# A change to a kernel

A Trainium2 kernel in raw Bass. Each change is traced through the code before it is run; then its result is given, and at the end why.

## The inputs

From the reference program:

~~~python
D_MODEL = 1024
BATCH = 1
SEQ = 512
DEPTH = 2
MIX_WIDTH = D_MODEL
A_WIDTH = MIX_WIDTH // 2
B_WIDTH = MIX_WIDTH - A_WIDTH
A_HEADS = 4
A_V_HEAD = A_WIDTH // A_HEADS
A_QK_HEAD = A_V_HEAD // 2
B_HEAD = 64
B_Q_HEADS = B_WIDTH // B_HEAD
B_KV_HEADS = 2
B_REP = B_Q_HEADS // B_KV_HEADS
GRID_W = 64
ROPE_THETA = 10000.0
NUM_BUCKETS = 32
MAX_DISTANCE = 128
Q_BLOCK = 128
EPS = 1e-6
SPLIT_SIZES = [A_WIDTH, A_WIDTH, A_WIDTH, A_WIDTH,
               B_WIDTH, B_KV_HEADS * B_HEAD, B_KV_HEADS * B_HEAD, B_WIDTH]
IN_COLS = sum(SPLIT_SIZES)
SPLIT_POINTS = [int(v) for v in np.cumsum(SPLIT_SIZES)[:-1]]
N_META = 16
BLOCK = 128
A_HEADS_2 = 8
A_HEAD_DIM = 64
IDX_HEADS = 8
IDX_DIM = 64
TOPK_MAX = 256
N_BUCKETS = 32
B_HEADS = 4
B_QK_DIM = 128
B_V_DIM = 256
ROPE_BASE = 10000.0
C_HEADS = 16
C_HEAD_DIM = 64
D_FF = 2816
CONV_WIDTH = 3
A_Q = A_HEADS_2 * A_HEAD_DIM
A_IQ = IDX_HEADS * IDX_DIM
B_QK = B_HEADS * B_QK_DIM
B_V = B_HEADS * B_V_DIM
EVEN_OUT = A_Q + B_V
def setup_inputs(seed=0):
    out = dict(first_inputs(seed))
    for name, value in second_inputs(seed + 1).items():
        if name != "x":
            out[name + "_2"] = value
    return out
def setup_inputs(seed=0):
    import zlib
    import numpy as np
    out = dict(_drawn_inputs(seed))
    spreads = {}
    factors = {'q_norm_g': 7.156,
     'k_norm_g': 6.982,
     'even_gn_gain_2': 3.692,
     'ffn_conv_b_2': 8.0,
     'rel_bias_2': 3.351}
    for name, (base, spread) in spreads.items():
        noise = np.random.default_rng([zlib.crc32(name.encode()), seed]).standard_normal(out[name].shape)
        drawn = base * np.exp(spread * noise) if base else spread * noise
        out[name] = __import__('jax').numpy.asarray(drawn.astype(out[name].dtype))
    for name, factor in factors.items():
        out[name] = (out[name] * factor).astype(out[name].dtype)
    return out
~~~

## The kernel

This version passes the check below. Parts that the changes do not touch are left out, as marked.

~~~python
import math
from contextlib import ExitStack
import numpy as np
import concourse.bass as bass
from concourse import mybir
F32 = mybir.dt.float32
F32R = mybir.dt.float32r
ACT = mybir.ActivationFunctionType
ALU = mybir.AluOpType
AX = mybir.AxisListType
P = 128
D = 1024
KD = D // P
SEQ = 512
NB1 = SEQ // P
META = 16
TOK = META + SEQ
NB2 = -(-TOK // P)
PAD = NB2 * P
HALF = TOK // 2
# ... lines 21 to 39 left out
FF_HALF = FF_CHUNKS // 2
# ... lines 41 to 44 left out
COUNT_START = 8
PANEL = 2048
class Count:
    def __init__(self, sem):
        self.sem, self.base = sem, COUNT_START
    def at(self, n):
        return self.base + n
# ... lines 52 to 60 left out
    half = BUCKETS // 2
# ... lines 62 to 79 left out
    before = (n[:, None] < n[None, :]).astype(f)
# ... lines 81 to 88 left out
def open_core(nc, ctx, dram):
# ... lines 90 to 96 left out
        return into.enter_context(nc.sbuf_tensor(own(name), shape, dt, side=side))
    def ps(name, shape, into=ctx):
        return into.enter_context(nc.psum_tensor(own(name), shape, F32))
    def count(name):
        counter = Count(ctx.enter_context(nc.semaphore(name)))
        c.counters.append(counter)
        return counter
    c.sb, c.ps, c.count = sb, ps, count
    c.hT = sb("hT", [P, KD, TOK])
    c.square = sb("square", [P, 7, P])
    c.eye, c.may_see, c.rank_mask, c.logit_mask, c.before, c.from_key_on, c.flip = (
        c.square[:, i, :] for i in range(7))
# ... lines 109 to 112 left out
    c.raw = [sb(f"panel_raw{j}", [P, PANEL]) for j in range(2)]
    c.hi = [sb(f"panel_hi{j}", [P, PANEL], F32R) for j in range(2)]
    c.lo = [sb(f"panel_lo{j}", [P, PANEL], F32R) for j in range(2)]
    c.landed = [count(f"panel_landed{j}") for j in range(2)]
    c.hi_made, c.lo_made = count("panel_hi_made"), count("panel_lo_made")
    c.product_ready = count("product_ready")
    c.act_took, c.dve_took = count("act_took_product"), count("dve_took_product")
# ... lines 120 to 139 left out
    c.mixed = count("mixed")
# ... lines 141 to 201 left out
    c.y_hi = count("y_hi")
    c.y_lo = count("y_lo")
# ... lines 204 to 220 left out
        count(name) for name in ("index_keys", "index_added", "rank_step", "bias_next", "bias_rest"))
# ... lines 222 to 225 left out
        count(name) for name in ("tables_landed", "lines_stored", "lines_repeated", "bias_landed"))
    c.line_made, c.line_scaled = count("line_made"), count("line_scaled")
# ... lines 228 to 233 stand in the diff
class Panels:
    def __init__(self, c):
        self.c, self.list, self.landings, self.uses = c, [], [], [0, 0]
    def extend(self, product):
        first = len(self.list)
        for s, seg in enumerate(product.segments):
# ... lines 240 to 246 left out
    def load(self, sp, g):
        if g >= len(self.list):
            return
        product, seg, i, _ = self.list[g]
        if g >= 2:
            sp.wait_ge(self.c.lo_made.sem, COUNT_START + g - 1)
        for out, src in seg.load(panel_view(self.c.raw[g % 2], product), i):
            sp.dma_start(out, src).then_inc(self.c.landed[g % 2].sem, 16)
    def hi(self, act, g):
        if g >= len(self.list):
            return
        c, product = self.c, self.list[g][0]
        used = product.chunks * product.cols
        act.wait_ge(c.landed[g % 2].sem, COUNT_START + self.landings[g])
        if g >= 2:
            act.wait_ge(c.product_ready.sem, COUNT_START + self.list[g - 2][3])
        act.activation(c.hi[g % 2][:, 0:used], c.raw[g % 2][:, 0:used], ACT.Copy).then_inc(c.hi_made.sem, 1)
    def lo(self, dve, g):
        if g >= len(self.list):
            return
        c, product = self.c, self.list[g][0]
        used = product.chunks * product.cols
        dve.wait_ge(c.hi_made.sem, COUNT_START + g + 1)
        dve.tensor_tensor(c.lo[g % 2][:, 0:used], c.raw[g % 2][:, 0:used], c.hi[g % 2][:, 0:used].bitcast(F32),
                          ALU.subtract).then_inc(c.lo_made.sem, 1)
    def split(self, pe, g):
        c, product = self.c, self.list[g][0]
        pe.wait_ge(c.lo_made.sem, COUNT_START + g + 1)
# ... lines 275 to 277 left out
def hold(eng, passed):
    eng.sem_inc(passed.sem, 1)
def stream(c, pe, bank, times, blocks=4):
    for _ in range(times):
        pe.matmul(bank[:, 0:blocks * P], c.eye, c.square[:, 0:blocks, :].rearrange("p a n -> p (a n)"), start=True, stop=True)
class Chain:
    def __init__(self, eng, counter, start=0):
        self.eng, self.counter, self.n = eng, counter, start
    def step(self, ins):
        self.n = self.n + 1
        ins.then_inc(self.counter.sem, 1)
        self.eng.wait_ge(self.counter.sem, self.counter.at(self.n))
def block_starts(tokens):
    return [min(u, tokens - P) for u in range(0, tokens, P)]
def token_split(first):
    return (0, SEQ // 2, SEQ) if first else (0, HALF, TOK)
class Segment:
    def __init__(self, panels, load, tiles, take):
        self.panels, self.load, self.tiles, self.take = panels, load, tiles, take
class Product:
    def __init__(self, c, chunks, cols, segments, dmas=1):
        self.chunks, self.cols, self.segments, self.dmas = chunks, cols, segments, dmas
        self.first = None
def panel_view(slot_tile, product):
    return slot_tile[:, 0:product.chunks * product.cols].rearrange("p (k n) -> p k n", k=product.chunks)
def wide_tile(pe, out, weight, w_hi, w_lo, act_hi, act_lo, chunks, split, before_chunk=None, between=None):
    for k in range(chunks):
        if before_chunk is not None:
            before_chunk(k)
        for x, (w, a) in enumerate(((w_hi, act_hi), (w_hi, act_lo), (w_lo, act_hi))):
            if between is not None:
                between(3 * k + x)
            for b, (u, v) in enumerate(zip(split[:-1], split[1:])):
                to = out[b] if isinstance(out, tuple) else out[:, b, 0:v - u]
# ... lines 312 to 314 left out
def row_tile(pe, out, at, u, v, w_hi, w_lo, act_hi, act_lo, chunks, before_chunk=None, between=None):
# ... lines 316 to 324 left out
def product_stage(c, product, acts, split, ring, solo=False):
    nc, panels = c.nc, c.panels
    act_hi, act_lo = acts
    first = product.first
    n_panels = sum(s.panels for s in product.segments)
    n_tiles = sum(s.panels * len(s.tiles) for s in product.segments)
    tile_0 = panels.tiles_before(first)
    with ExitStack() as stage:
        psum = [c.ps(f"product{r}", [P, 2, 512], stage) for r in range(ring)]
        def take_tiles(who, eng, took, g):
            _, seg, i, _ = panels.list[g]
            at = panels.tiles_before(g) - tile_0
            for j in range(len(seg.tiles)):
                if (who == "dve") if solo else ((at + j) % 2 == (0 if who == "act" else 1)):
                    eng.wait_ge(c.product_ready.sem, COUNT_START + tile_0 + at + j + 1)
                    seg.take(who, eng, i, j, psum[(at + j) % ring]).then_inc(took.sem, 1)
        with nc.Block() as block:
# ... lines 342 to 356 left out
            def _(pe):
                for g in range(first, first + n_panels):
                    _, seg, i, _ = panels.list[g]
                    w_hi, w_lo = panels.split(pe, g)
                    for j, tile in enumerate(seg.tiles):
                        at = panels.tiles_before(g) - tile_0 + j
                        out = psum[at % ring]
                        if solo:
                            pe.wait_ge(c.dve_took.sem, c.dve_took.at(at - ring + 1))
# ... lines 366 to 372 left out
                        done.then_inc(c.product_ready.sem, 1)
# ... lines 374 to 399 left out
def led_product_stage(c, product, src, tokens, gain, split, update=None, side=None, opened=False):
    nc, panels = c.nc, c.panels
    first = product.first
    n_panels = sum(s.panels for s in product.segments)
    tile_0 = panels.tiles_before(first)
# ... lines 405 to 413 left out
    def wait_taken(pe, at):
        took = c.act_took if by_act(at) else c.dve_took
        pe.wait_ge(took.sem, took.at(sum(by_act(n) == by_act(at) for n in range(at + 1))))
    with ExitStack() as stage:
        norm = Rstd(c, stage, lambda k: src[:, k, :], tokens, squares=side.room_for_squares() if side is not None else None, whole=True, spread=wide)
        parts = Parts(c, stage, src, tokens, gain, room=whole)
# ... lines 420 to 422 left out
        sums, columns = (free[:, 0:tokens], free[:, 1016:1024]) if own else (banks[:, 5, :], banks[:, 7, 504:512])
# ... lines 424 to 434 left out
        with nc.Block() as block:
# ... lines 436 to 503 left out
            def _(pe):
# ... lines 505 to 508 left out
                for g in range(first, first + n_panels):
                    _, seg, i, _ = panels.list[g]
                    w_hi, w_lo = panels.split(pe, g)
# ... lines 512 to 564 left out
def out_normed_stage(c, product, acts, split, gain, mix, spread):
    nc, panels = c.nc, c.panels
    act_hi, act_lo = acts
    first, RING = product.first, 3
    n_panels = sum(s.panels for s in product.segments)
    tile_0 = panels.tiles_before(first)
    with ExitStack() as stage:
# ... lines 572 to 574 left out
        with nc.Block() as block:
# ... lines 576 to 598 left out
            def _(pe):
                for k in range(KD):
                    if k % 2 == 0:
                        w_hi, w_lo = panels.split(pe, first + k // 2)
# ... lines 603 to 713 left out
        self.parts = [(u, min(u + 512, table)) for u in range(0, table, 512)]
    def room(self, stage):
        self.rows = self.c.sb(f"rows_{self.hot_name}", [BUCKETS, self.heads], into=stage)
# ... lines 717 to 724 left out
    def slide(self, sp, to, width, landed, heads=None):
        u, v = heads or (0, self.heads)
        rows = bass.AP(self.repeated.tensor, P - 1 + u * self.table, [[self.heads * self.table - 1, P], [self.table, v - u], [1, width]])
# ... lines 728 to 736 left out
def turn_stage(c, src, chunks, tiles, rows_of_last, plain=None, parts=None, scale=None, product=None):
    nc = c.nc
    tokens = (tiles - 1) * P + rows_of_last
# ... lines 740 to 793 left out
        rows = [c.sb(f"out_rows{n}", [P, 512], into=stage) for n in range(UNITS)]
# ... lines 795 to 847 left out
    units = [(h, b) for h in range(A) for b in range(NB1)]
# ... lines 849 to 859 left out
        mixed = [c.ps(f"mixed{j}", [P, 512], stage) for j in range(2)]
# ... lines 861 to 982 left out
    units = [(j, b, m) for j in range(2) for b in range(blocks) for m in range(1 if diff else 2)]
# ... lines 984 to 1005 left out
        mixed = [c.ps(f"mixed{j}", [P, 512], stage) for j in range(2)]
# ... lines 1007 to 1203 left out
def T_tiles():
    return [("T", lambda w, k, u=u: w[:, k, u:u + P]) for u in (0, P)]
# ... lines 1206 to 1209 left out
def columns(weight, start, cols):
    rows = weight.rearrange("(k p) n -> p k n", p=P)
    def load(out, i):
        return [(out, rows[:, :, bass.ds(start + cols * i, cols)])]
    return load
# ... lines 1215 to 1227 left out
    qk_tile, gate_tile, rows = (lambda p, j: cell.qk[:, 2 * p + j, :]), (lambda p, j: cell.gate[:, 2 * p + j, :]), (lambda: cell.rows)
    into = Product(c, KD, 256, [Segment(1, columns(weight_in, 0, 256), T_tiles(), spread_into(qk_tile, SEQ)),
                                Segment(3, columns(weight_in, 2048, 256), N_tiles(NB1), scaled_rows_into(rows, start=BQ)),
                                Segment(3, columns(weight_in, 256, 256), T_tiles(), spread_into(lambda p, j: qk_tile(p + 1, j), SEQ)),
                                Segment(2, columns(weight_in, 2816, 256), T_tiles(), spread_into(gate_tile, SEQ)),
                                Segment(2, columns(weight_in, 1024, 256), N_tiles(NB1), scaled_rows_into(rows, start=AV)),
                                Segment(2, columns(weight_in, 1536, 256), N_tiles(NB1), scaled_rows_into(rows, start=AG, func=ACT.Silu))])
# ... lines 1235 to 1247 left out
        n, half = self.HEADS * B_D, self.HEADS * B_D // 2
        self.qk = cell.rows[:, :, BQ:BQ + n]
        self.squares = [room[:, n * j:n * (j + 1)] for j in range(2)]
        self.parts = [[c.sb(f"rope_part{m}{j}", [P, half], into=stage)[:] for m in range(3)] + [room[:, 2 * n + half * j:2 * n + half * (j + 1)]]
                      for j in range(2)]
# ... lines 1253 to 1256 left out
        self.product = c.sb("lambda_product", [P, A_DQK], into=stage)
# ... lines 1258 to 1341 left out
def heads_stage(c, layer, lam_init, cell, y, y_parts, out, out_product):
    nc = c.nc
    H, PAIRS, HALVES = B_HEADS, B_HEADS // 2, (slice(0, B_D), slice(B_D, P))
# ... lines 1345 to 1348 left out
        slot = [[t[:, SEQ * n:SEQ * (n + 1)] for t in (c.hi[side], c.lo[side]) for n in range(4)]
                for side in (next_panel % 2, 1 - next_panel % 2)]
# ... lines 1351 to 1365 left out
        mixed = [c.ps(f"heads_mixed{j}", [P, SEQ], stage) for j in range(2)]
# ... lines 1367 to 1485 left out
                def out_high(m):
                    act.wait_ge(c.head_out.sem, c.head_out.at(2 * m + 2))
                    act.activation(y_parts[0][:, PAIRS + m, :], out[m % 2], ACT.Copy).then_inc(c.y_hi.sem, 1)
# ... lines 1489 to 1646 left out
                def out_low(m):
                    after_last(c.y_lo, m + 1)
                    pool.wait_ge(c.y_hi.sem, c.y_hi.at(m + 1))
                    pool.tensor_tensor(y_parts[1][:, PAIRS + m, :], out[m % 2], y_parts[0][:, PAIRS + m, :].bitcast(F32),
                                       ALU.subtract).then_inc(c.y_lo.sem, 1)
# ... lines 1652 to 1697 left out
    into, out = products
# ... lines 1699 to 1701 left out
        cell.rows = c.sb("rows", [P, NB1, ROWS1], into=layer_tiles)
# ... lines 1703 to 1710 left out
            y_parts = [c.sb(f"y_{n}", [P, KD, SEQ], F32R, into=stage) for n in ("hi", "lo")]
# ... lines 1712 to 1719 left out
def selected_stage(c, cell, mask, sliding, columns_bias, values, spare):
    nc = c.nc
    H, HALVES, MAX_ROW = A2_HEADS, (slice(0, 64), slice(64, P)), (64, 0)
    mask_of = lambda b: mask[b] if b else c.logit_mask
    with ExitStack() as stage:
        slot = [t[:, PAD * n:PAD * (n + 1)] for t in (*c.hi, *c.lo) for n in range(3)]
# ... lines 1726 to 1738 left out
        mixed = [c.ps(f"selected_mixed{j}", [P, 512], stage) for j in range(2)]
        first = z[:, 1, Stick.BANK:Stick.BANK + META]
# ... lines 1741 to 2050 left out
    nc, panels = c.nc, c.panels
# ... lines 2052 to 2055 left out
    tile_0 = panels.tiles_before(opening)
# ... lines 2057 to 2128 left out
class IndexSide(Side):
# ... lines 2130 to 2132 left out
    HALVES = (slice(0, 64), slice(64, P))
# ... lines 2134 to 2151 left out
        first = self.PER_TILE * (at - self.FIRST_SCORED)
# ... lines 2153 to 2174 left out
        c, last = self.c, seen(NB2 - 1) - (NB2 - 1) * P
# ... lines 2176 to 2187 left out
        at, x, rows = self.place(b), seen(b), self.query[h % 4][:, (b - 1) * P:b * P]
# ... lines 2189 to 2196 left out
        c, rows = self.c, self.HALVES[h % 2]
# ... lines 2198 to 2200 left out
    def relu_units(self, act, at):
        c = self.c
        for n in self.units_of(at):
# ... lines 2204 to 2208 left out
            place = self.place(b)
# ... lines 2210 to 2241 left out
        before = 2 * n * r
# ... lines 2243 to 2271 left out
    def pool(self, pool):
        c = self.c
        last = [c.zeroed, 2]
# ... lines 2275 to 2282 left out
        def query_low(h):
            rows, slot = self.HALVES[h % 2], self.query[h % 4]
# ... lines 2285 to 2313 left out
        heads, half = 2 * R_HEADS, R_DK // 2
        self.c, self.rows = c, rows
        y = shared_first(shared)[1]
        self.parts = [y[:, m, :].rearrange("p (h n) -> p h n", h=heads) for m in range(4)]
# ... lines 2318 to 2337 left out
def retention_stage(c, rows, y):
# ... lines 2339 to 2343 left out
    with ExitStack() as stage:
        slot = [t[:, PAD * n:PAD * (n + 1)] for t in (*c.hi, *c.lo) for n in range(2)]
# ... lines 2346 to 2359 left out
        with nc.Block() as block:
# ... lines 2361 to 2436 left out
            def _(dve):
                def low_part(h, key):
                    dve.wait_ge(c.staged_hi.sem, c.staged_hi.at(2 * h + key + 1))
                    dve.scalar_tensor_tensor(out=low[key][h % 2][:, 0:TOK], in0=turn[:, 0:TOK], scalar=scale[key],
                                             in1=high[key][h % 2][:, 0:TOK].bitcast(F32), op0=ALU.mult,
                                             op1=ALU.subtract).then_inc(c.staged_lo.sem, 1)
# ... lines 2443 to 2502 left out
def add_to_h(c, tiles):
    def take(who, eng, p, j, psum):
        h = two(row_of(c.hT, tiles * p + j))
        return eng.tensor_tensor(h, h, halves(psum, TOK), ALU.add)
    return take
def even_products(c, cell):
    w_in, w_out = c.dram["even_w_in_2"][0], c.dram["even_w_out_2"][0]
# ... lines 2510 to 2532 left out
def even_layer(c, cell, products, shared, update):
    retention, selected, out = products
    split = token_split(False)
    with ExitStack() as layer:
# ... lines 2537 to 2541 left out
        with ExitStack() as half:
            cell.qk = c.sb("qk", [P, 8, TOK], into=half)
            with ExitStack() as attention:
                cell.values = c.sb("values", [P, NB2, 4, 192], into=attention)
                score = [None, *(y[:, b, 0:512] for b in range(1, NB2 - 1)), c.sb("score_last", [P, TOK], into=attention)[:]]
                spare = [y[:, b, 0:512] for b in (0, NB2 - 1)]
# ... lines 2548 to 2555 left out
                selected_stage(c, cell, score, sliding, by_columns, cell.values, spare)
            with ExitStack() as stage:
                parts = [c.sb(f"y_{n}", [P, 12, TOK], F32R, into=stage) for n in ("hi", "lo")]
                joined_product_stage(c, out, cell.qk, y[:, :, 512:1536], parts, split)
def odd_products(c):
    w_in, w_out = c.dram["odd_w_in_2"][0], c.dram["odd_w_out_2"][0]
    segments = []
    for group in range(S_HEADS // 4):
        for third in range(3):
# ... lines 2565 to 2571 stand in the diff
              ((1, P, 400, 512), (0, 0, 32, 912)),
              ((2, 2 * P, 272, 1024), (3, 3 * P, 144, 1296), (4, 4 * P, META, 1440)))
    BANK = 432
# ... lines 2575 to 2577 left out
    def packed(place):
        return place if place < 1024 else place - 1024 + 512 + Stick.BANK
# ... lines 2580 to 2594 left out
def odd_tiles(first):
    tiles, taken = [], {"H": 0, "N": 0}
    for group in range(S_HEADS // 4):
        for third in range(3):
            kind = "N" if third == 2 else "H"
            for m in range(5 if kind == "N" else 4):
                j, half = (m, 0) if kind == "N" else divmod(m, 2)
                tiles.append(OddTile(len(tiles), first + 3 * group + third, m == 0, kind if kind == "N" else "QK"[third], group, j, half,
# ... lines 2603 to 2609 stand in the diff
    starts = block_starts(TOK)
    tiles = odd_tiles(first)
# ... lines 2612 to 2617 stand in the diff
            return None if at is None else tiles[at]
        group, m = divmod(h, GROUP)
        order = (AFTER_FIRST, AFTER_MIX, AFTER_SCORE) if m < GROUP - 1 else (AFTER_FIRST, AFTER_REST, AFTER_MIX, AFTER_SCORE)
        if group + 1 == H // GROUP or slot not in order:
            return None
        return tiles[PER_GROUP * (group + 1) + 3 * m + order.index(slot)]
    with ExitStack() as stage:
        parts = Parts(c, stage, c.hT, TOK, 5)
# ... lines 2626 to 2633 left out
        norm = Rstd(c, stage, lambda k: c.hT[:, k, :], TOK, squares=[soft[:, 0:TOK], soft[:, TOK:2 * TOK]], total=weight[0][:, 0:TOK])
# ... lines 2635 to 2638 left out
        never_last = c.sb("stick_never_last", [P, META], F32R, into=stage)
        allowed = c.sb("stick_allowed", [P, META], into=stage)
        z = [c.ps(f"stick_z{j}", [P, 3, 512], stage) for j in range(2)]
        mixed = c.ps("stick_mixed", [P, 512], stage)
        product = c.ps("product", [P, 512], stage)
# ... lines 2644 to 2649 stand in the diff
            return mixed if tile.n < PER_GROUP and tile.n % 2 else product
        HALVES = (slice(0, 64), slice(64, P))
# ... lines 2652 to 2659 left out
        def wait_tile(eng, tile):
            eng.wait_ge(c.product_ready.sem, COUNT_START + tile_0 + tile.n + 1)
        def rows_of(h):
            return slice(64 * (h % 2), 64 * (h % 2) + 64)
        def y_of(part, h):
            return q[part][rows_of(h), h // 2, META:TOK]
# ... lines 2666 to 2672 stand in the diff
                def take(tile):
                    if tile is None:
# ... lines 2675 to 2686 left out
                def key_high(h):
                    if h >= H:
                        return
                    act.wait_ge(c.qk_taken.sem, c.qk_taken.at(8 * (h // GROUP) + 4 + 2 * ((h // 2) % 2) + 2))
# ... lines 2691 to 2711 left out
                for h in range(-2, H):
                    if h >= 0:
                        last_exp(h, 0)
                    key_high(h + 2)
# ... lines 2716 to 2721 stand in the diff
                    if new < H:
                        x = soft
# ... lines 2724 to 2729 left out
                    take(tile_in(h, AFTER_SCORE))
                    if new < H:
# ... lines 2732 to 2737 stand in the diff
                    if tile is None:
                        return
                    if tile.opens and tile.panel > first:
                        panels.lo(dve, tile.panel + 1)
                    if tile.kind != "N":
                        wait_tile(dve, tile)
                        if tile.half == 0:
                            if tile.kind == "Q" and tile.group:
                                dve.wait_ge(c.qk_lo.sem, c.qk_lo.at(2 * (2 * tile.group + tile.j)))
                            elif tile.kind == "K" and tile.group > 1:
                                dve.wait_ge(c.k_low.sem, c.k_low.at(GROUP * (tile.group - 2) + 2 * tile.j + 2))
                        at = slice(HALF * tile.half, HALF * (tile.half + 1))
                        dve.tensor_tensor(taken_of(tile)[:, at], bank_of(tile)[:, 0:HALF], norm.spread[:, at],
                                          ALU.mult).then_inc(c.qk_taken.sem, 1)
                def result(h):
                    dve.wait_ge(c.mixed.sem, c.mixed.at(h + 1))
# ... lines 2754 to 2759 stand in the diff
                chain = Chain(dve, c.dve_step)
                chain.step(dve.tensor_scalar(allowed[:], c.before[:, P - META:P], c.before[:, P - META:P - META + 1], None,
                                             ALU.subtract))
                dve.tensor_scalar(never_last[:], allowed[:], 1.0, -NEVER, ALU.subtract, ALU.mult).then_inc(c.stick_constants.sem, 1)
                panels.lo(dve, first + 1)
                dve.wait_ge(c.rstd_ready.sem, c.rstd_ready.at(1))
                for n in range(LEAD):
# ... lines 2767 to 2776 stand in the diff
                        dve.wait_ge(c.plus_lo_pool.sem, c.plus_lo_pool.at(new))
                        dve.wait_ge(c.plus_lo_dve.sem, c.plus_lo_dve.at(new))
                        for part in range(2):
                            dve.wait_ge(c.z_ready.sem, c.z_ready.at(2 * new + part + 1))
# ... lines 2781 to 2786 stand in the diff
                            dve.scalar_tensor_tensor(out=Stick.of(x, part), in0=Stick.banks(z[new % 2], part), scalar=0.125,
                                                     in1=Stick.of(x, part), op0=ALU.mult, op1=ALU.max).then_inc(c.plus_made.sem, 1)
# ... lines 2789 to 2798 stand in the diff
                def after_last(counter, n):
                    pool.wait_ge(last[0].sem, last[0].at(last[1]))
                    last[:] = counter, n
                def low(tile):
                    if tile is not None and tile.kind == "Q" and tile.half == 1:
                        m = 2 * tile.group + tile.j
                        pool.wait_ge(c.qk_hi.sem, c.qk_hi.at(m + 1))
                        for n, rows in enumerate(HALVES):
                            after_last(c.qk_lo, 2 * m + n + 1)
                            pool.tensor_tensor(queries_of(tile, n, HALVES[1 - n]), taken_of(tile)[rows, :],
                                               queries_of(tile, n, rows).bitcast(F32), ALU.subtract).then_inc(c.qk_lo.sem, 1)
                def key_low(h):
                    if h < H:
# ... lines 2812 to 2814 left out
                        pool.tensor_tensor(k_low[h % 2][rows, :], key_of(h), k_twice[h % 2][rows, :].bitcast(F32),
                                           ALU.subtract).then_inc(c.k_low.sem, 1)
# ... lines 2817 to 2822 left out
                for h in range(-2, H):
                    key_low(h + 2)
                    for slot in range(4):
                        low(tile_in(h, slot))
                    new = h + 2
                    if new < H:
                        pool.wait_ge(c.plus_hi.sem, c.plus_hi.at(2 * new + 2))
                        after_last(c.plus_lo_pool, new + 1)
                        pool.tensor_tensor(Stick.of(plus_lo[new % 2], 1), Stick.of(soft, 1),
                                           Stick.of(plus_hi[new % 2], 1).bitcast(F32), ALU.subtract).then_inc(c.plus_lo_pool.sem, 1)
# ... lines 2833 to 2838 stand in the diff
                def run(tile):
                    if tile is None:
# ... lines 2841 to 2843 left out
                    last[0] = tile
# ... lines 2845 to 2847 left out
                    w_hi, w_lo = split
                    out = bank_of(tile)
                    for chunk in range(KD):
                        if tile.n == 0:
                            parts.wait(pe, chunk)
                        for x, (w, a) in enumerate(((w_hi, parts.hi), (w_hi, parts.lo), (w_lo, parts.hi))):
                            begin, end = chunk == 0 and x == 0, chunk == KD - 1 and x == 2
                            if tile.kind == "N":
                                at = starts[tile.j]
                                done = pe.matmul(out[:, 0:256], a[:, chunk, at:at + P], w[:, chunk, :], start=begin, stop=end,
                                                 skip_group_check=True)
# ... lines 2859 to 2862 left out
                    done.then_inc(c.product_ready.sem, 1)
# ... lines 2864 to 2888 left out
                def add_up(h, part):
# ... lines 2890 to 2892 left out
                    for bank in ((0,), (1, 2))[part]:
                        for t, u, n, place in Stick.PIECES[bank]:
                            out = z[h % 2][:, bank, place % 512:place % 512 + n]
                            for by in range(t, NB2):
# ... lines 2897 to 2900 left out
                                for x in (plus_hi, plus_lo):
                                    done = pe.matmul(out[:, v_0 - u:n], (keys_on if by == t else keys_all)[:],
                                                     x[h % 2][:, at:at + u + n - v_0], start=False, stop=(x is plus_lo),
                                                     skip_group_check=True)
                    done.then_inc(c.rest_ready.sem, 1)
                def mix(h):
                    pe.wait_ge(c.stick_made.sem, c.stick_made.at(2 * h + 2))
                    pe.wait_ge(c.v_taken.sem, c.v_taken.at(NB2 * (h // GROUP + 1)))
                    pe.wait_ge(c.y_lo.sem, c.y_lo.at(h - 1))
                    value = v[(h // GROUP) % 2]
                    head = slice(64 * (h % GROUP), 64 * (h % GROUP) + 64)
                    for t in BLOCKS2:
                        u = max(t * P, META)
# ... lines 2914 to 2920 stand in the diff
                    if n == 4:
                        norm.pe_sums(pe, sums, sums[:, 1528:1536])
                    run(tiles[n])
                pe.wait_ge(c.stick_constants.sem, c.stick_constants.at(5))
                for h in range(-2, H):
# ... lines 2926 to 2941 stand in the diff
    c.stick_constants.base += 5
    c.v_taken.base += 5 * H // GROUP
    c.qk_taken.base += 8 * H // GROUP
    c.qk_hi.base += 2 * H // GROUP
# ... lines 2946 to 2948 left out
    c.k_low.base += H
    for counter in (c.z_ready, c.z_bounded, c.z_exp, c.z_log, c.plus_made, c.plus_hi, c.rest_ready, c.stick_made):
# ... lines 2951 to 2963 stand in the diff
    products = []
    for half in range(2):
        first = half * FF_HALF
        def load_inner(out, i, first=first):
            at = slice(P * (first + i), P * (first + i + 1))
# ... lines 2969 to 2971 left out
        products.append(Product(c, KD, 256, [Segment(FF_HALF, load_inner, T_tiles(), None)], dmas=2))
        products.append(Product(c, FF_HALF, P, [Segment(KD, load_down, [("T", lambda w, k: w[:, k, :])], None)]))
    return products
class Rstd:
# ... lines 2976 to 2989 left out
    def pool_add(self, pool, k):
# ... lines 2991 to 2994 left out
        else:
            pool.wait_ge(c.sum_added.sem, c.sum_added.at(k))
            pool.tensor_tensor(total, total, self.squares[k % 2], ALU.add).then_inc(c.sum_added.sem, 1)
    def pe_sums(self, pe, sums, columns=None):
# ... lines 2999 to 3001 left out
        for n, (square, start, stop) in enumerate(parts):
# ... lines 3003 to 3010 left out
            if self.columns:
                for t, u in enumerate(self.starts):
                    done = pe.matmul(columns[:, t:t + 1], square[:, u:u + P], c.ones[:, 0:1], start=start, stop=stop,
                                     skip_group_check=True)
# ... lines 3015 to 3032 left out
class Parts:
# ... lines 3034 to 3040 left out
    def dve_lo(self, dve, k):
        c = self.c
        dve.wait_ge(c.norm_hi.sem, c.norm_hi.at(k + 1))
        dve.scalar_tensor_tensor(out=self.lo[:, k, 0:self.tokens], in0=self.src[:, k, :], scalar=c.gains[:, self.gain, k:k + 1],
                                 in1=self.hi[:, k, 0:self.tokens].bitcast(F32), op0=ALU.mult,
                                 op1=ALU.subtract).then_inc(c.norm_used_dve.sem, 1)
# ... lines 3047 to 3051 left out
class LastNorm:
# ... lines 3053 to 3056 left out
    def act_square(self, act, j):
        c = self.c
        act.wait_ge(c.last_added.sem, c.last_added.at(j - 1))
        act.activation(self.squares[j % 2][:], c.hT[:, j, META:TOK], ACT.Square).then_inc(c.last_squared.sem, 1)
    def pool_add(self, pool, j):
# ... lines 3062 to 3065 left out
        else:
            pool.wait_ge(c.last_added.sem, c.last_added.at(j))
            pool.tensor_tensor(self.total[:], self.total[:], self.squares[j % 2][:], ALU.add).then_inc(c.last_added.sem, 1)
# ... lines 3069 to 3074 left out
def ffn_layer(c, layer, products, last=None):
# ... lines 3076 to 3090 left out
    tile_0 = panels.tiles_before(first)
    def tile_at(g, j):
        return panels.tiles_before(g) - tile_0 + j
    with ExitStack() as stage:
        norm = Rstd(c, stage, lambda k: c.hT[:, k, :], TOK, columns=False)
        parts = Parts(c, stage, c.hT, TOK, 6 + layer)
        hi, lo = (c.sb(f"inner_{n}", [P, FF_HALF, width], F32R, into=stage) for n in ("hi", "lo"))
# ... lines 3098 to 3109 left out
        with nc.Block() as block:
# ... lines 3111 to 3206 left out
            def _(pe):
                for half in range(2):
                    for i in range(FF_HALF):
                        g = first + half * per_half + i
                        w_hi, w_lo = panels.split(pe, g)
                        for j in range(2):
# ... lines 3213 to 3216 left out
                            tokens = split if j else gate_split
# ... lines 3218 to 3222 left out
                    for j in range(KD):
                        g = first + half * per_half + FF_HALF + j
                        w_hi, w_lo = panels.split(pe, g)
# ... lines 3226 to 3238 left out
def two_blocks(nc, dram):
    with ExitStack() as ctx:
# ... lines 3241 to 3260 left out
        with ExitStack() as end:
            last = LastNorm(c, end)
# ... lines 3263 to 3268 left out
def kernel(**inputs):
# ... lines 3270 to 3275 left out
    for name, a in {**{n: inputs[n] for n in _INS}, **tables()}.items():
        a = _np.ascontiguousarray(a)
        arrays[f"in_{name}_dram"] = a
        dram[name] = nc.dram_tensor(f"in_{name}_dram", a.shape, _mybir.dt.from_np(a.dtype), kind="ExternalInput").ap()
    dram["out"] = nc.dram_tensor("out_dram", (1, SEQ, D), F32, kind="ExternalOutput").ap()
    two_blocks(nc, dram)
    return _run(nc, [arrays], core_ids=[0]).results[0]["out_dram"]
~~~

## The check

Each version is built for the chip and then run in the instruction-level simulator with its race detector on. The run must end, and the outputs must be finite and agree with the reference within bounds. A version can fail by a data race, a semaphore race, a deadlock, NaN or inf, wrong values, a read of memory that it has not written, or a refusal by the build. The simulator fills memory that was never written with NaN and refuses most reads of bytes that still belong to an earlier tile.

## Change 1, to the kernel above

~~~diff
--- before.py
+++ after.py
@@ -228,6 +228,7 @@
     c.zeroed = count("zeroed")
     c.k_twice, c.k_low = count("k_twice"), count("k_low")
     c.first_taken = count("first_taken")
+    c.meta_hi, c.meta_lo = count("meta_hi"), count("meta_lo")
     c.rows_cleared = count("rows_cleared")
     c.panels = Panels(c)
     return c
@@ -2565,7 +2566,11 @@
             tiles = [("H", j, half) for j in range(2) for half in range(2)] if third < 2 else [("N", u) for u in block_starts(TOK)]
             segments.append(Segment(1, columns(w_in, 1024 * third + 256 * group, 256), tiles, None))
     into = Product(c, KD, 256, segments)
-    out = Product(c, KD, 256, [Segment(4, columns(w_out, 0, 256), T_tiles(), add_to_h(c, 2))])
+    rows = w_out.rearrange("(k p) n -> p k n", p=P)
+    def two_chunks(at):
+        return lambda to, i: [(to, rows[:, 2 * at:2 * at + 2, :])]
+    units = [("O", m, half) for m in range(KD) for half in range(2)]
+    out = Product(c, 2, D, [Segment(1, two_chunks(at), units if at % 2 else [], None) for at in range(4)])
     return into, out
 class Stick:
     PIECES = (((0, META, SEQ, 0),),
@@ -2603,7 +2608,7 @@
                                      taken[kind]))
                 taken[kind] += 1
     return tiles
-def odd_stage(c, into, q):
+def odd_stage(c, into, out, q):
     nc, panels = c.nc, c.panels
     first = into.first
     tile_0 = panels.tiles_before(first)
@@ -2612,6 +2617,14 @@
     H, GROUP, PER_GROUP = S_HEADS, 4, 13
     LEAD = 10
     AFTER_FIRST, AFTER_REST, AFTER_MIX, AFTER_SCORE = range(4)
+    out_first, OUT_UNITS = out.first, 2 * KD
+    EARLY_UNITS = {(12, AFTER_SCORE): 2, (13, AFTER_FIRST): 1, (13, AFTER_REST): 1, (13, AFTER_MIX): 1, (13, AFTER_SCORE): 2,
+                   (14, AFTER_FIRST): 1, (14, AFTER_REST): 1, (14, AFTER_MIX): 1, (14, AFTER_SCORE): 2, (15, AFTER_FIRST): 1,
+                   (15, AFTER_REST): 1, (15, AFTER_MIX): 2}
+    SECOND_HALVED, LAST_HALVED = (12, AFTER_FIRST), {(13, AFTER_SCORE): 2, (14, AFTER_SCORE): 3}
+    def early_units(h, slot):
+        at = [n for place, n in EARLY_UNITS.items() if place < (h, slot)]
+        return range(sum(at), sum(at) + EARLY_UNITS.get((h, slot), 0))
     def tile_in(h, slot):
         if h < 0:
             at = {(-2, AFTER_SCORE): LEAD, (-1, AFTER_FIRST): LEAD + 1, (-1, AFTER_SCORE): LEAD + 2}.get((h, slot))
@@ -2644,6 +2657,31 @@
         sums = z[0][:].rearrange("p b n -> p (b n)")
         first_queries = product[:, 384:512].rearrange("p (a n) -> p a n", a=KD)
         lead_banks = [product[:], mixed[:], *(z[1][:, n, :] for n in range(3))]
+        late_banks = [z[j][:, n, :] for j in range(2) for n in range(3)]
+        spare = [t[:].rearrange("p k n -> p (k n)") for t in (parts.hi, parts.lo)]
+        def out_bank(n):
+            return product[:] if n < OUT_UNITS else late_banks[n % len(late_banks)]
+        def out_parts(i):
+            g = out_first + i
+            if i < 2:
+                return c.hi[g % 2][:], c.lo[g % 2][:]
+            return tuple(t[:, PANEL * (i - 2):PANEL * (i - 1)] for t in spare)
+        def out_high(act, i):
+            g = out_first + i
+            act.wait_ge(c.landed[g % 2].sem, COUNT_START + panels.landings[g])
+            act.wait_ge(c.product_ready.sem, COUNT_START + tile_0 + len(tiles))
+            act.activation(out_parts(i)[0], c.raw[g % 2][:], ACT.Copy).then_inc(c.hi_made.sem, 1)
+        def out_low(dve, i):
+            g = out_first + i
+            dve.wait_ge(c.hi_made.sem, COUNT_START + g + 1)
+            dve.tensor_tensor(out_parts(i)[1], c.raw[g % 2][:], out_parts(i)[0].bitcast(F32), ALU.subtract).then_inc(c.lo_made.sem, 1)
+        def out_ready(n):
+            return COUNT_START + tile_0 + len(tiles) + n + 1
+        def split_between(h, slot, eng, make):
+            if (h, slot) == SECOND_HALVED:
+                make(eng, 1)
+            if (h, slot) in LAST_HALVED:
+                make(eng, LAST_HALVED[h, slot])
         def bank_of(tile):
             if tile.n < LEAD:
                 return lead_banks[tile.n % len(lead_banks)]
@@ -2666,7 +2704,7 @@
         with nc.Block() as block:
             @block.sync
             def _(sp):
-                for g in range(first, first + 3 * H // GROUP):
+                for g in range(first, first + 3 * H // GROUP + 4):
                     panels.load(sp, g + 2)
             @block.scalar
             def _(act):
@@ -2716,6 +2754,7 @@
                     take(tile_in(h, AFTER_FIRST))
                     if h >= 0:
                         last_exp(h, 1)
+                    split_between(h, AFTER_FIRST, act, out_high)
                     take(tile_in(h, AFTER_REST))
                     take(tile_in(h, AFTER_MIX))
                     new = h + 2
@@ -2732,6 +2771,8 @@
                         for part in range(2):
                             act.wait_ge(c.plus_made.sem, c.plus_made.at(2 * new + part + 1))
                             act.activation(Stick.of(plus_hi[new % 2], part), Stick.of(x, part), ACT.Copy).then_inc(c.plus_hi.sem, 1)
+                    split_between(h, AFTER_SCORE, act, out_high)
+                panels.hi(act, out_first + 4)
             @block.vector
             def _(dve):
                 def take(tile):
@@ -2754,6 +2795,20 @@
                     dve.tensor_copy(y_of(0, h), mixed[rows_of(h), :]).then_inc(c.y_hi.sem, 1)
                     dve.wait_ge(c.y_hi.sem, c.y_hi.at(h + 1))
                     dve.tensor_tensor(y_of(1, h), mixed[rows_of(h), :], y_of(0, h).bitcast(F32), ALU.subtract).then_inc(c.y_lo.sem, 1)
+                def place_first(n, u, v):
+                    dve.wait_ge(c.mixed.sem, c.mixed.at(2 * v))
+                    to = [part[:, u:v, 0:META] for part in q]
+                    dve.tensor_copy(to[0], first_queries[:, u:v, :]).then_inc(c.meta_hi.sem, 1)
+                    dve.wait_ge(c.meta_hi.sem, c.meta_hi.at(n + 1))
+                    dve.tensor_tensor(to[1], first_queries[:, u:v, :], to[0].bitcast(F32), ALU.subtract).then_inc(c.meta_lo.sem, 1)
+                def add_out(n):
+                    m, half = divmod(n % OUT_UNITS, 2)
+                    x = c.hT[:, m, HALF * half:HALF * (half + 1)]
+                    dve.wait_ge(c.product_ready.sem, out_ready(n))
+                    dve.tensor_tensor(x, x, out_bank(n)[:, 0:HALF], ALU.add).then_inc(c.dve_took.sem, 1)
+                def add_early(h, slot):
+                    for n in early_units(h, slot):
+                        add_out(n)
                 for chunk in range(KD):
                     parts.dve_lo(dve, chunk)
                 dve.tensor_scalar(never[:], c.before, 1.0, -NEVER, ALU.subtract, ALU.mult).then_inc(c.stick_constants.sem, 1)
@@ -2767,10 +2822,16 @@
                     take(tiles[n])
                 for h in range(-2, H):
                     take(tile_in(h, AFTER_FIRST))
+                    add_early(h, AFTER_FIRST)
                     take(tile_in(h, AFTER_REST))
+                    add_early(h, AFTER_REST)
+                    split_between(h, AFTER_FIRST, dve, out_low)
+                    if h == H - GROUP:
+                        place_first(0, 0, 6)
                     if h >= 1:
                         result(h - 1)
                     take(tile_in(h, AFTER_MIX))
+                    add_early(h, AFTER_MIX)
                     new = h + 2
                     if new < H:
                         x = soft
@@ -2781,6 +2842,7 @@
                             dve.tensor_scalar(Stick.of(x, part), Stick.banks(z[new % 2], part), 0.125, 40.0, ALU.mult,
                                               ALU.min).then_inc(c.z_bounded.sem, 1)
                     take(tile_in(h, AFTER_SCORE))
+                    add_early(h, AFTER_SCORE)
                     if new < H:
                         for part in range(2):
                             dve.wait_ge(c.z_log.sem, c.z_log.at(2 * new + part + 1))
@@ -2789,10 +2851,12 @@
                         dve.wait_ge(c.plus_hi.sem, c.plus_hi.at(2 * new + 1))
                         dve.tensor_tensor(Stick.of(plus_lo[new % 2], 0), Stick.of(x, 0), Stick.of(plus_hi[new % 2], 0).bitcast(F32),
                                           ALU.subtract).then_inc(c.plus_lo_dve.sem, 1)
+                    split_between(h, AFTER_SCORE, dve, out_low)
                 result(H - 1)
-                dve.tensor_copy(q[0][:, :, 0:META], first_queries).then_inc(c.y_hi.sem, 1)
-                dve.wait_ge(c.y_hi.sem, c.y_hi.at(H + 1))
-                dve.tensor_tensor(q[1][:, :, 0:META], first_queries, q[0][:, :, 0:META].bitcast(F32), ALU.subtract)
+                place_first(1, 6, KD)
+                panels.lo(dve, out_first + 4)
+                for n in range(OUT_UNITS, 2 * OUT_UNITS):
+                    add_out(n)
             @block.gpsimd
             def _(pool):
                 last = [c.zeroed, 2]
@@ -2833,6 +2897,32 @@
             @block.tensor
             def _(pe):
                 split, last = [], [None]
+                ran = [0]
+                def run_out(n):
+                    m, half = divmod(n % OUT_UNITS, 2)
+                    base = 2 * (n // OUT_UNITS)
+                    if n == 0:
+                        wait_taken(tiles[-1])
+                    elif n < OUT_UNITS:
+                        pe.wait_ge(c.dve_took.sem, c.dve_took.at(n))
+                    else:
+                        pe.wait_ge(c.dve_took.sem, c.dve_took.at(max(n - len(late_banks) + 1, OUT_UNITS)))
+                    for i in (base, base + 1):
+                        pe.wait_ge(c.lo_made.sem, COUNT_START + out_first + i + 1)
+                        pe.wait_ge(c.y_lo.sem, c.y_lo.at(4 * i + 4))
+                        pe.wait_ge(c.meta_lo.sem, c.meta_lo.at((1, 1, 1, 2)[i]))
+                        w_hi, w_lo = (t.rearrange("p (k n) -> p k n", k=2) for t in out_parts(i))
+                        for k in range(2):
+                            tokens = slice(HALF * half, HALF * (half + 1))
+                            for x, (w, part) in enumerate(((w_hi, q[0]), (w_hi, q[1]), (w_lo, q[0]))):
+                                done = pe.matmul(out_bank(n)[:, 0:HALF], w[:, k, P * m:P * (m + 1)], part[:, 2 * i + k, tokens],
+                                                 start=(i == base and k == 0 and x == 0), stop=(i == base + 1 and k == 1 and x == 2),
+                                                 skip_group_check=True)
+                    done.then_inc(c.product_ready.sem, 1)
+                    ran[0] = n + 1
+                def run_early(h, slot):
+                    for n in early_units(h, slot):
+                        run_out(n)
                 def wait_taken(tile):
                     took = c.v_taken if tile.kind == "N" else c.qk_taken
                     pe.wait_ge(took.sem, took.at(tile.taken_before + 1))
@@ -2914,7 +3004,10 @@
                         at = Stick.stored(t, u)
                         pe.matmul(mixed[rows_of(h), u - META:], value[:, t, head], weight[h % 2][:, at:at + TOK - u],
                                   start=(t == 0), stop=(t == NB2 - 1), skip_group_check=True)
-                    wait_taken(last[0])
+                    if ran[0]:
+                        pe.wait_ge(c.dve_took.sem, c.dve_took.at(ran[0]))
+                    else:
+                        wait_taken(last[0])
                     pe.matmul(first_queries[rows_of(h), h // 2, :], value[:, 0, head], weight[h % 2][:, Stick.FIRST:Stick.FIRST + META],
                               start=False, stop=True, skip_group_check=True).then_inc(c.mixed.sem, 1)
                 for n in range(LEAD):
@@ -2926,16 +3019,22 @@
                     if h >= 0:
                         add_up(h, 0)
                     run(tile_in(h, AFTER_FIRST))
+                    run_early(h, AFTER_FIRST)
                     if h >= 0:
                         add_up(h, 1)
                     run(tile_in(h, AFTER_REST))
+                    run_early(h, AFTER_REST)
                     if h >= 1:
                         mix(h - 1)
                     run(tile_in(h, AFTER_MIX))
+                    run_early(h, AFTER_MIX)
                     if h + 2 < H:
                         score(h + 2)
                     run(tile_in(h, AFTER_SCORE))
+                    run_early(h, AFTER_SCORE)
                 mix(H - 1)
+                for n in range(OUT_UNITS, 2 * OUT_UNITS):
+                    run_out(n)
         norm.close()
         parts.close()
     c.dve_step.base += 1
@@ -2951,13 +3050,15 @@
         counter.base += 2 * H
     for counter in (c.plus_lo_dve, c.plus_lo_pool, c.mixed, c.y_lo):
         counter.base += H
-    c.y_hi.base += H + 1
+    c.y_hi.base += H
+    c.meta_hi.base += 2
+    c.meta_lo.base += 2
+    c.dve_took.base += 2 * OUT_UNITS
 def odd_layer(c, products):
     into, out = products
     with ExitStack() as layer:
         q = [c.sb(f"q_{part}", [P, KD, TOK], F32R, into=layer) for part in ("hi", "lo")]
-        odd_stage(c, into, q)
-        product_stage(c, out, q, token_split(False), 2, solo=True)
+        odd_stage(c, into, out, q)
 def ffn_products(c, layer):
     up, gate = (c.dram[n][layer].rearrange("(k p) n -> p k n", p=P) for n in ("ffn_w_up_2", "ffn_w_gate_2"))
     down = c.dram["ffn_w_down_2"][layer].rearrange("(k p) n -> p k n", p=P)
~~~

### Trace

1. Hunks in order.
- Counters `meta_hi` and `meta_lo` are added.
- `odd_products`: `out` becomes four panels of 2 chunks x 1024 columns, with 0, 16, 0 and 16 tiles.
- `odd_stage` takes `out`; `EARLY_UNITS` and the two `HALVED` tables are added.
- Helpers: six late banks (all of `z`), `spare` over `parts.hi`/`parts.lo`, `out_high`, `out_low`.
- sync: four more loads. ACT: `out_high` at two slots, then `panels.hi(out_first + 4)`.
- DVE: `place_first`, `add_out`, `out_low`, `panels.lo(out_first + 4)`; the old tail is removed.
- PE: `run_out`, a changed wait in `mix`, 16 late units.
- Bases: `y_hi` H, `meta_*` 2, `dve_took` 32. `odd_layer` drops `product_stage`.

2. Panel layout. `Product(c, 2, D, ...)` uses 2 x 1024 = 2048 columns, which is PANEL. `rows[:, 2 * at:2 * at + 2, :]` has shape [128, 2, 1024] and matches `panel_view`; `at` is bound through `two_chunks`. The matmul takes `w[:, k, P*m:P*(m+1)]` against `part[:, 2*i + k, tokens]`, so row chunk 2i+k meets head chunk 2i+k. `y_of` stores head h at chunk h//2, rows 64*(h%2), which is feature 64h. All eight chunks are covered: i = 0, 1 in units 0..15, i = 2, 3 in units 16..31.

3. Counts. The early units sum as 2+1+1+1+2+1+1+1+2+1+1+2 = 16 = OUT_UNITS. With 13 tiles for each of four groups there are 52, so unit n raises `product_ready` to tile_0+52+n+1, which is `out_ready(n)`. DVE performs 32 `add_out` calls and the base moves by 32. `y_hi` now gets only 16 increments from `result`, base H. `place_first` runs twice, base 2.

4. Is every out panel split exactly once? `take` calls `panels.lo(dve, tile.panel + 1)` when a panel opens; panel first+11 therefore makes out panel 0. ACT's matching lines are partly left out, but `hi_made` must precede `lo` there. Panel 1 comes at (12, AFTER_FIRST), panel 2 at (13, AFTER_SCORE), panel 3 at (14, AFTER_SCORE), and out_first+4 at the end. `hi_made` and `lo_made` climb in panel order. The sync loop reaches out_first+5; each load waits for `lo_made` of the panel two earlier, so `raw` is free.

5. Does a split overwrite live weights? `out_high(1)` fills the slot of panel first+11 after all 52 tiles are ready. Panels 2 and 3 go to `spare`: 8 x 528 = 4224 elements if the tile is TOK wide, and 4096 are needed. The same wait covers PE's reads of `parts`, and `norm_used_dve` feeds `parts.wait` before those tiles. `out_low` writes `parts.lo` after `hi_made`, so it inherits the order. `panels.hi(out_first + 4)` reuses panel 0's slot and waits on `list[out_first + 2][3]`, the count through unit 15. Units 16..31 read only `spare`, so overwriting `c.hi` and `c.lo` then is harmless.

6. Can `place_first(0, 0, 6)` collide with PE in the `product` bank? It runs at h = 12 after waiting `mixed.at(12)`, so `mix(11)` has finished its `first_queries` matmul. PE's next write there is `run_out(0)` at (12, AFTER_SCORE). Before its first matmul, i = 0 waits `meta_lo.at(1)`, which the second read raises. The accesses are ordered. `place_first(1, 6, KD)` follows `mixed.at(16)`, after which PE uses only `z`.

7. Early units against adds and `mix`. Unit n waits `dve_took.at(n)`, so one bank is enough. At h = 13 units 2 and 3 precede `mix(12)`; `ran` is 4 and `mix` waits `dve_took.at(4)` before touching `first_queries`. At h = 15, `mix(15)` waits 16, and DVE adds units 14 and 15 after `result(14)`. No read of the bank overlaps a PE write.

8. Do unit starts damage `first_queries`? Each start clears the bank's bits, and per the Trainium skill's page on PSUM only the bits go, not the data. Columns 384..511 lie outside 0..263. A later `first_queries` matmul with `start=False` meets clear bits on fresh columns and quadrants and overwrites. Values from heads 0..11 stay until copied, and those of 12..15 until the end.

9. Does `place_first(0)` overwrite queries that are still needed? `q` may hold queries; the defining lines are left out. It writes chunks 0..5, heads 0..11, columns 0..15, and PE issued those heads' scores before `mix(11)`; MATMULs complete in order, as the skill's TensorE page says. Chunks 6 and 7 wait for the last mix. Unit reads of chunks 0..3 wait `y_lo.at(4)` and `at(8)`; late units wait 12, 16 and `meta_lo.at(2)`.

10. Deadlock, walked at h = 12. PE runs add_up(12,0), add_up(12,1), `mix(11)`, score(14), then unit 0. ACT does `last_exp(12, 1)`, then `out_high(1)`. DVE waits for it in `out_low(1)`, then `place_first`, `result(11)`, the score work for 14, then adds 0 and 1. PE needs `lo_made` and `meta_lo`, both earlier in DVE's queue than those adds. At h = 13 DVE adds 2 and 3 before `result(12)`, as PE needs. At the end DVE does `result(15)`, `place_first(1)`, and `panels.lo`, whose ACT partner needs only its panel's load and unit 15. PE's unit 16 needs 16 adds, already done. Every wait points backwards.

11. Late banks. Unit 16 uses index 4 and unit 22 reuses it after `dve_took.at(17)`, the add of unit 16. Heads 14 and 15 have finished with `z`: `mix(15)` waits `stick_made.at(32)`. Unit 16 adds to the same `hT` range as unit 0, ordered through PE's wait on 16 adds and then `product_ready`. Earlier readers of `hT` feed the scaled `parts` and the norm, which precede the units.

12. Legality. DVE reads one PSUM operand per instruction and writes SBUF; weights and `q` are F32R. Each unit is 264 columns, below 512. PSUM stays at 3+3+1+1 = 8 banks. Two semaphores are added, and the full count is not printed.

13. No fault was found. The riskiest new access is DVE reading `first_queries` in the bank that unit 0 restarts; `pe.wait_ge(c.meta_lo.sem, c.meta_lo.at((1, 1, 1, 2)[i]))` closes it. The remaining risk lies in left-out lines. The forecast is a pass.

Verdict before the run: it passes the check (chance of passing: 86 in 100).

### Result

The version passed the check. It also gave the right result on a Trainium2 chip.

## Why change 1 passed

A near version failed with a data race:

~~~text
PsumBankConflict: PSUM bank conflict (core 0): DVE READ(product) and the earlier PE WRITE(product) both use PSUM bank 7, partitions 0-31, and nothing orders them: the earlier instruction is PE instruction #12561 and engine DVE is only synchronized with PE instructions through #12537.
Prior Instruction I-21699 :  PE Matmult out=[dt.float32@product_set:[[512, 128], [1, 264]]] in=[dt.float32r@scaled_hi_5_set+3696:[[4224, 128], [1, 264]], dt.float32r@panel_lo1_set+1792:[[2048, 128], [1, 128]]] start_tensor_calc=False stop_tensor_calc=True tile_size=(128, 128) tile_position=(0, 0)  update:S[product_ready]++1
[cut]
~~~

From that version to this one (the hunks that bear on the fault; 4 others are left out):

~~~diff
--- before.py
+++ after.py
@@ -2796,5 +2796,4 @@
                     dve.wait_ge(c.y_hi.sem, c.y_hi.at(h + 1))
                     dve.tensor_tensor(y_of(1, h), mixed[rows_of(h), :], y_of(0, h).bitcast(F32), ALU.subtract).then_inc(c.y_lo.sem, 1)
-                PLACED = {9: (0, 0, 4), 13: (1, 4, 6)}
                 def place_first(n, u, v):
                     dve.wait_ge(c.mixed.sem, c.mixed.at(2 * v))
@@ -2828,8 +2827,8 @@
                     add_early(h, AFTER_REST)
                     split_between(h, AFTER_FIRST, dve, out_low)
+                    if h == H - GROUP:
+                        place_first(0, 0, 6)
                     if h >= 1:
                         result(h - 1)
-                    if h in PLACED:
-                        place_first(*PLACED[h])
                     take(tile_in(h, AFTER_MIX))
                     add_early(h, AFTER_MIX)
~~~

The weak place is `place_first`, where DVE reads `first_queries` in the `product` bank, which PE also uses for tiles and output units. The line that keeps it right is `if h == H - GROUP:` before `place_first(0, 0, 6)`. At h = 12, `tile_in` gives None for the last group, so no input tile follows `mix(11)`. The next PE write is unit 0, held by `pe.wait_ge(c.meta_lo.sem, ...)`.

The near version has `PLACED = {9: (0, 0, 4), 13: (1, 4, 6)}` and calls it after `result(h - 1)`. At h = 9 the order on PE is `mix(8)`, then tile 39 + 3 + 1 = 43 at AFTER_MIX. That tile waits on no placement.

The message likely names tile 43. It is group 3, K, j 0, half 0. Its last matmul reads chunk 7 of `scaled_hi_5_set` (7 x 528 = 3696) and of an 8 x 256 panel (7 x 256 = 1792). Also 12561 - 12537 = 24 = 8 x 3 matmuls, one tile, after the last PE instruction DVE had synchronized with.

The rule, from the message and the Trainium skill's PSUM page, is that two engines on one bank and quadrant need an order even at different columns.

The trace in hindsight. The forecast was right. Step 6 decided it: it placed the read after `mixed.at(12)` and held unit 0 behind `meta_lo.at(1)`. It did not say why no input tile can follow at h = 12, namely the None from `tile_in`; the near version fails at that point. Step 10 errs in one order: on DVE, `add_early(h, AFTER_SCORE)` stands before the part of the score work for 14 that waits on `z_log`, so adds 0 and 1 come between the two parts of that work and not after all of it. Its conclusion holds, since `out_low(1)` and `place_first` still come before those adds. Step 7 puts `mix(15)` at h = 15, but `mix(H - 1)` runs after the loop; its wait for 16 adds is right. Steps 4, 5, 9 and 12 rested partly on left-out lines: ACT's `take`, the width of the `parts` tiles, where queries live, and the semaphore total. The run settles those doubts for the simulator, and the chip run gave the right result.

To carry over. When a read of a PSUM bank is moved earlier among interleaved work, list every later write of the other engine into that bank, including other columns, and find the wait that holds each behind the read.
